# A change to a kernel

A Trainium2 kernel in Tile for eight cores. Each change is traced through the code before it is run; then its result is given, and at the end why.

## The inputs

From the reference program:

~~~python
D_MODEL = 2048
BATCH = 1
SEQ = 512
DEPTH = 1
N_MIXERS = 4
HEAD_DIM = 128
N_HEADS = D_MODEL // HEAD_DIM
D_FF = 4 * D_MODEL
EPS = 1e-6
NEG = -1e30
BIG = 1e4
CONV_WIDTH = 3
NSA_KV_GROUPS = 4
NSA_HPG = N_HEADS // NSA_KV_GROUPS
CMP_LEN = 32
CMP_STRIDE = 16
SEL_LEN = 64
SEL_TOPK = 16
WINDOW = 512
Q_BLOCK = 128
SEL_Q_CHUNK = 64
POOL_WINDOWS = (2, 4, 8, 16)
POOL_GROUP = D_MODEL // len(POOL_WINDOWS)
NSA_IN_WIDTH = N_HEADS * HEAD_DIM + 6 * NSA_KV_GROUPS * HEAD_DIM + 3 * N_HEADS
kernel_name = 'hybrid_interleaved_conv_nsa_pool_stickbreak'
_drawn_inputs = setup_float32
def setup_float32(seed: int = 0) -> dict:
    key = jax.random.key(0)
    ks = iter(jax.random.split(key, 32))
    f32 = jnp.float32
    D, dh, L = D_MODEL, HEAD_DIM, CMP_LEN
    nA, nB, nC, nD = (_n_layers_of(kd) for kd in range(N_MIXERS))
    def nrm(shape, fan_in, mult=1.0):
        return jax.random.normal(next(ks), shape, f32) * (mult * fan_in ** -0.5)
    def gain(shape):
        return 1.0 + 0.05 * jax.random.normal(next(ks), shape, f32)
    return {
        'x': jax.random.normal(next(ks), (BATCH, SEQ, D), f32),
        'mix_norm': gain((DEPTH, D)),
        'mlp_norm': gain((DEPTH, D)),
        'mlp_w1': nrm((DEPTH, D, D_FF), D),
        'mlp_w2': nrm((DEPTH, D_FF, D), D_FF),
        'conv_w_in': nrm((nA, D, 3 * D), D),
        'conv_w': nrm((nA, CONV_WIDTH, D), CONV_WIDTH),
        'conv_w_out': nrm((nA, D, D), D),
        'nsa_w_in': nrm((nB, D, NSA_IN_WIDTH), D),
        'nsa_q_gain': gain((nB, dh)),
        'nsa_k_gain': gain((nB, 3, dh)),
        'nsa_cmp_pos': 0.5 * jax.random.normal(next(ks), (nB, 2, L, dh), f32),
        'nsa_cmp_w1': nrm((nB, 2, L * dh, dh), L * dh),
        'nsa_cmp_w2': nrm((nB, 2, dh, dh), dh),
        'nsa_w_out': nrm((nB, N_HEADS * dh, D), N_HEADS * dh),
        'pool_w': nrm((nC, len(POOL_WINDOWS), POOL_GROUP, POOL_GROUP), POOL_GROUP),
        'pool_scale': gain((nC, D)),
        'sb_w_in': nrm((nD, D, 3 * N_HEADS * dh), D),
        'sb_q_gain': gain((nD, dh)),
        'sb_k_gain': gain((nD, dh)),
        'sb_w_out': nrm((nD, N_HEADS * dh, D), N_HEADS * dh),
    }
def setup_float32(seed=0):
    import zlib
    import numpy as np
    out = dict(_drawn_inputs(seed))
    spreads = {}
    factors = {}
    for name, (base, spread) in spreads.items():
        noise = np.random.default_rng([zlib.crc32(name.encode()), seed]).standard_normal(out[name].shape)
        drawn = base * np.exp(spread * noise) if base else spread * noise
        out[name] = jnp.asarray(drawn.astype(out[name].dtype))
    for name, factor in factors.items():
        out[name] = (out[name] * factor).astype(out[name].dtype)
    return out
def setup_inputs():
    return {k: jnp.asarray(v).astype(jnp.bfloat16) for k, v in setup_float32(0).items()}
~~~

## The kernel

This version passes the check below.

~~~python
from concourse import bass, mybir
from concourse.masks import make_identity
D, S, NCORE, FF = 2048, 512, 8, 8192
CH = D // NCORE
FC = FF // NCORE
KT = D // 128
H = S // 2
EPS = 1e-6
BF, F32 = mybir.dt.bfloat16, mybir.dt.float32
ALU = mybir.AluOpType
ACTF = mybir.ActivationFunctionType
ENG = mybir.EngineType
EVENS_ODDS = list(range(0, KT, 2)) + list(range(1, KT, 2))
CORES = ("core_a", "core_b", "hbm")
GROUPS = [list(range(8))]
def input_shard_spec():
    return {
        "conv_w_out": (None, None, CORES),
        "mlp_w1": (None, None, CORES),
        "mlp_w2": (None, None, CORES),
    }
def kernel(tc, ins, outs):
    nc = tc.nc
    out = outs[0]
    x = ins["x"][0]
    w_in = ins["conv_w_in"][0].rearrange("(k p) (j c) -> p k j c", p=128, j=3)
    w_out = ins["conv_w_out"][0].rearrange("(k p) c -> p k c", p=128)
    w1 = ins["mlp_w1"][0].rearrange("(k p) c -> p k c", p=128)
    w2 = ins["mlp_w2"][0].rearrange("(r f p) c -> p r f c", p=128, r=8)
    with (
        tc.tile_pool(name="const", bufs=1) as const,
        tc.tile_pool(name="wts", bufs=1) as wts,
        tc.tile_pool(name="act", bufs=1) as act,
        tc.tile_pool(name="big", bufs=8) as big,
        tc.tile_pool(name="mid", bufs=4) as mid,
        tc.tile_pool(name="tmp", bufs=2) as tmp,
        tc.tile_pool(name="ps", bufs=1, space=bass.MemoryType.PSUM) as ps,
        tc.manual_schedule(engines={ENG.PE, ENG.SP, ENG.Activation, ENG.DVE}),
    ):
        def bank(i, dt=F32):
            return ps.tile([128, 512 if dt == F32 else 1024], dt, tag=f"b{i}", name=f"b{i}")
        count = [0]
        def gather(dst, src):
            dst = dst[:]
            count[0] += 1
            with tc.collective(replica_groups=GROUPS, shared_outs=[dst], sems=1, stream=f"s{count[0] % 4}") as cc:
                (recv,) = cc.sems
                inc = cc.remote_dma_broadcast_einops(dst, src, remote_sem=recv, repeat="R p f -> S p R f")
                cc.wait_inc(recv, inc, acquire=[dst])
        local = [list(range(4)), list(range(2))]
        xr = [act.tile([128, 2, len(local[h]) * 128], BF, tag=f"s{2 - h}", name=f"xr{h}") for h in range(2)]
        xo = act.tile([128, 4, CH], BF, name="xo")
        grow = const.tile([KT, 128], BF, name="grow")
        rows = const.tile([4, 2 * 128], BF, name="rows")
        junk = const.tile([128, 512], BF, name="junk")
        nc.vector.memset(junk[:], 0.0)
        warm = const.tile([128, 2], F32, name="warm")
        nc.vector.memset(warm[:], 1.0)
        ident = const.tile([128, 128], BF, name="ident")
        make_identity(nc, ident[:])
        ones = const.tile([128, 1], BF, name="ones")
        nc.gpsimd.memset(ones[:], 1.0)
        xc = x.rearrange("(c p) d -> p c d", p=128)
        gain_rows = ins["mix_norm"][0].rearrange("(k p) -> k p", p=128)
        order = local[0] + [k for k in EVENS_ODDS if k not in local[0]]
        win = [big.tile([128, 4, 3, CH], BF, tag="big", name=f"win{g}") for g in range(4)]
        def wk(k, j, m):
            i = order.index(k)
            return win[i // 4][:, i % 4, j, m * 128 : (m + 1) * 128]
        def paced(dst, src, after):
            d = nc.sync.dma_start(dst, src)
            if after is not None:
                tc.add_manual_dep(d.ins, after.ins.name, mybir.DependencyInfo(mybir.DependencyClass.Sync, mybir.DependencyReason.DATA), reason="pace loads")
        def load_win(i, after=None, n=2):
            for i in range(i, i + n):
                paced(win[i // 4][:, i % 4], w_in[:, order[i], :, own], after)
        nc.scalar.dma_start(xr[0][:], xc[:, 0:2, 0 : len(local[0]) * 128])
        nc.scalar.dma_start(grow[:], gain_rows)
        nc.scalar.sqrt(warm[:], warm[:])
        pid = nc.sync.partition_id()
        own = bass.ds(pid * CH, CH)
        load_win(0, n=1)
        nc.sync.dma_start(xo[:, 0:2, :], xc[:, 0:2, own])
        load_win(1)
        nc.sync.dma_start(xr[1][:], xc[:, 2:4, 0 : len(local[1]) * 128])
        load_win(3)
        wo = wts.tile([128, KT, CH], BF, name="wo")
        w1s = wts.tile([128, KT, FC], BF, name="w1s")
        w2s = wts.tile([128, 8, 8, CH], BF, name="w2s")
        loads1 = [(w1s[:, k : k + 4, q : q + 256], w1[:, k : k + 4, q : q + 256]) for q in range(0, FC, 256) for k in range(0, KT, 4)]
        loads2 = loads1[12:] + [(w2s[:, f // 2, r : r + 4, :], w2[:, r : r + 4, f // 2, :]) for f in range(0, 16, 2) for r in (0, 4)]
        wps = bank(0)
        for _ in range(7):
            nc.tensor.matmul(wps[:], junk[:, 0:128], junk[:], start=True, stop=True)
        gains = const.tile([128, KT], F32, name="gains")
        pid_v = nc.vector.partition_id()
        own_gain = [gains[:, bass.ds(pid_v * 2 + m, 1)] for m in range(2)]
        vec = const.tile([128, 8], F32, name="vec")
        xL = [act.tile([128, len(local[h]), H], BF, tag=f"s{3 + h}", name=f"xL{h}") for h in range(2)]
        xT0 = [mid.tile([128, 8, H], BF, tag="mid", name=f"xT0{m}") for m in range(2)]
        xT1 = big.tile([128, KT, H], BF, tag="big", name="xT1")
        xT1v = xT1[:].rearrange("p (r m) t -> p r m t", r=8)
        xoT = act.tile([128, 2, 2, H], BF, name="xoT")
        xsh = act.tile([128, 2, 2, H], BF, tag="s0", name="xsh")
        rb = const.tile([128, S], F32, name="rb")
        rb2 = const.tile([128, S], F32, name="rb2")
        def rowcols(i, dst, src, n, times=1):
            vps = bank(i, BF)
            for m in range(times):
                nc.tensor.transpose(vps[:, m * n : (m + 1) * n], src[:, m * 128 : (m + 1) * 128], ident[0:n, 0:n])
            nc.vector.tensor_copy(dst[:, 0 : n * times], vps[:, 0 : n * times])
        def own_transposed(tps, h, m):
            for c in range(2):
                nc.tensor.transpose(tps[:, (2 * m + c) * 128 : (2 * m + c + 1) * 128], xo[:, 2 * h + c, m * 128 : (m + 1) * 128], ident[:])
        def own_evac(tps, h, m):
            ev = nc.vector.tensor_scalar(xsh[:, h, m, :], tps[:, m * H : (m + 1) * H], own_gain[m], None, ALU.mult)
            nc.scalar.copy(xoT[:, h, m, :], tps[:, m * H : (m + 1) * H])
            return ev
        rowcols(5, gains, grow, KT)
        def local_transposed(tps, src, ks):
            for i, k in enumerate(ks):
                for c in range(2):
                    nc.tensor.transpose(tps[:, (2 * i + c) * 128 : (2 * i + c + 1) * 128], src[:, c, k * 128 : (k + 1) * 128], ident[:])
        def local_evac(tps, h, ks):
            for i, k in enumerate(ks):
                piece = tps[:, i * H : (i + 1) * H]
                if k % 2 == 0:
                    nc.vector.tensor_scalar(xL[h][:, k, :], piece, gains[:, k : k + 1], None, ALU.mult)
                else:
                    nc.scalar.mul(xL[h][:, k, :], piece, gains[:, k : k + 1])
        pieces = [(6, local[0][0:1]), (7, local[0][1:2]), (3, local[0][2:])]
        tpl = [bank(i, BF) for i, ks in pieces]
        for tps, (_, ks) in zip(tpl, pieces):
            local_transposed(tps, xr[0], ks)
            local_evac(tps, 0, ks)
        own_act = bass.ds(nc.scalar.partition_id() * CH, CH)
        def xT(k):
            return xL[0][:, k, :] if k in local[0] else xT0[k % 2][:, k // 2, :]
        def shared_stats(sumsq, tag):
            st = const.tile([128, 8], BF, name=f"st{tag}")
            nc.vector.tensor_copy(st[:, 0:4], sumsq[:])
            nc.vector.tensor_tensor(st[:, 4:8], sumsq[:], st[:, 0:4], ALU.subtract)
            SS = const.tile([128, 8, 8], BF, name=f"SS{tag}")
            gather(SS, st[:])
            return SS
        def mean_eps(SS, tag):
            r = const.tile([128, 4], F32, name=f"r{tag}")
            nc.vector.tensor_reduce(r[:], SS[:].rearrange("p r (h c) -> p c r h", h=2), mybir.AxisListType.XY, ALU.add)
            nc.vector.tensor_scalar(r[:], r[:], 1.0 / D, EPS, ALU.mult, ALU.add)
            return r
        def share_sumsq():
            ss = const.tile([128, 4], F32, name="ss")
            for c in range(4):
                scr = tmp.tile([128, CH], BF, tag="scr", name="scr")
                nc.scalar.activation(scr[:], xo[:, c, :], ACTF.Square, accum_out=ss[:, c : c + 1])
            return shared_stats(ss, "x")
        def rstds(SSx):
            rstd = mean_eps(SSx, "x")
            nc.vector.reciprocal(rstd[:], rstd[:])
            nc.scalar.sqrt(rstd[:], rstd[:])
            hl = const.tile([128, 2, 4], BF, name="hl")
            nc.vector.tensor_copy(hl[:, 0, :], rstd[:])
            nc.vector.tensor_tensor(hl[:, 1, :], rstd[:], hl[:, 0, :], ALU.subtract)
            return hl
        def rstds_by_row(hl):
            rps = bank(7)
            for c in range(4):
                for i in range(2):
                    nc.tensor.matmul(rps[:, c * 128 : (c + 1) * 128], hl[:, i, c : c + 1].to_broadcast([128, 128]), ident[:], start=i == 0, stop=i == 1)
            nc.scalar.copy(rb[:], rps[:])
            for h in range(2):
                nc.vector.tensor_tensor(rb2[:, h * H : (h + 1) * H], rb[:, h * H : (h + 1) * H], rb[:, h * H : (h + 1) * H], ALU.mult)
        tap = lambda t, m: vec[:, 4 * m + t : 4 * m + t + 1]
        ysh = act.tile([128, 2, 2, H], BF, tag="s1", name="ysh")
        u = [act.tile([128, S + 2], F32, name=f"u{m}") for m in range(2)]
        for m in range(2):
            nc.vector.memset(u[m][:, 0:2], 0.0)
        Y = [[None, None], [None, None]]
        def conv(h, parts):
            a, b = h * H, (h + 1) * H
            ys = [tmp.tile([128, H], F32, name="y", tag="y") for _ in parts]
            now = lambda m: u[m][:, 2 + a : 2 + b]
            for m, pc, pv in parts:
                nc.vector.tensor_tensor(now(m), pc, rb2[:, a:b], ALU.mult)
            for m, pc, pv in parts:
                nc.vector.tensor_tensor(now(m), now(m), pv, ALU.mult)
            for (m, pc, pv), y in zip(parts, ys):
                nc.vector.tensor_scalar(y[:], now(m), tap(2, m), None, ALU.mult)
            for t in (1, 0):
                for (m, pc, pv), y in zip(parts, ys):
                    nc.vector.scalar_tensor_tensor(y[:], u[m][:, t + a : t + b], tap(t, m), y[:], ALU.mult, ALU.add)
            for y in ys:
                nc.vector.tensor_tensor(y[:], y[:], rb[:, a:b], ALU.mult)
            return ys
        def gate(h, m, y, pb):
            nc.vector.tensor_tensor(ysh[:, h, m, :], y[:], pb, ALU.mult)
            Y[h][m] = mid.tile([128, 8, H], BF, tag="mid", name=f"Y{h}{m}")
            gather(Y[h][m], ysh[:, h, m, :])
        accs = [[], []]
        def acc(h, m, j):
            if h == 1 and j == 0:
                return accs[1][2 + m][:, 0:H]
            return accs[h][2][:, m * H : (m + 1) * H] if j == 0 else accs[h][m][:, (j - 1) * H : j * H]
        def contract(h, k, src, first, last, groups):
            for m, j in groups:
                mm = nc.tensor.matmul(acc(h, m, j), wk(k, j, m), src, start=first and (j == 1 or (j == 0 and (m == 0 or h == 1))), stop=last and (j == 2 or (j == 0 and (m == 1 or h == 1))))
            return mm
        def share_own(m):
            tpo = bank(7 - m, BF)
            own_transposed(tpo, 0, m)
            ev = own_evac(tpo, 0, m)
            gather(xT0[m], xsh[:, 0, m, :])
            return ev
        groups = [(0, 1), (0, 2), (0, 0), (1, 1), (1, 2), (1, 0)]
        accs[0] = [bank(i) for i in range(3)]
        for i, k in enumerate(order):
            mm = contract(0, k, xT(k), i == 0, i == KT - 1, groups)
            if i == 0:
                ev = share_own(0)
                load_win(5, ev)
            if i == len(local[0]) - 2:
                tpl = bank(6, BF)
                local_transposed(tpl, xr[1], local[1])
                local_evac(tpl, 1, local[1])
            if i == len(local[0]) - 1:
                load_win(7, ev, n=3)
                accs[1] = [bank(i) for i in range(3, 6)]
                for k1 in local[1]:
                    mm = contract(1, k1, xL[1][:, k1, :], k1 == 0, False, groups[:5])
                    if k1 == 1:
                        ev = share_own(1)
                nc.sync.dma_start(xo[:, 2:4, :], xc[:, 2:4, own])
                load_win(10, ev)
                nc.scalar.dma_start(rows[0:3, :], ins["conv_w"][0, :, own_act])
                nc.scalar.dma_start(rows[3:4, :], ins["mlp_norm"][0:1, own_act])
                SSx = share_sumsq()
            if i == 4:
                load_win(12, mm)
            if i == 6:
                load_win(14, mm)
            if i == 10:
                tpo = bank(7, BF)
                for m in range(2):
                    own_transposed(tpo, 1, m)
                for m in range(2):
                    nc.vector.tensor_scalar(xsh[:, 1, m, :], tpo[:, m * H : (m + 1) * H], own_gain[m], None, ALU.mult)
                    gather(xT1v[:, :, m, :], xsh[:, 1, m, :])
                nc.scalar.copy(xoT[:, 1].rearrange("p m t -> p (m t)"), tpo[:, 0 : 2 * H])
                rowcols(6, vec, rows, 4, 2)
                hl = rstds(SSx)
            if 10 <= i < 14:
                q = slice(4 * i - 40, 4 * i - 36)
                paced(wo[:, q, :], w_out[:, q, :], mm)
        rstds_by_row(hl)
        ys = conv(0, [(m, acc(0, m, 1), acc(0, m, 2)) for m in range(2)])
        for m in range(2):
            gate(0, m, ys[m], acc(0, m, 0))
        n = 0
        rest = [k for k in EVENS_ODDS if k not in local[1]]
        for m, j in ((0, 1), (0, 2), (1, 1), (1, 2), (0, 0), (1, 0)):
            if (m, j) == (1, 0):
                accs[1].append(bank(2))
                rest += local[1]
            for i, k in enumerate(rest):
                mm = contract(1, k, xL[1][:, k, :] if k in local[1] else xT1[:, k, :], i == 0 and len(rest) == KT, i == len(rest) - 1, [(m, j)])
                if i % 7 == 6 and n < 10:
                    paced(*loads1[n], mm)
                    n += 1
            if j == 2:
                Y[1][m] = conv(1, [(m, acc(1, m, 1), acc(1, m, 2))])[0]
            if j == 0:
                gate(1, m, Y[1][m], acc(1, m, 0))
        x1T = act.tile([128, 2, S], BF, tag="s3", name="x1T")
        zsh = act.tile([128, 2, 2, H], BF, tag="s0", name="zsh")
        sq1 = act.tile([128, 2, 2, H], BF, tag="s2", name="sq1")
        Z = [[None, None], [None, None]]
        for h in range(2):
            for m in range(2):
                p = bank((6, 7, 0, 1)[2 * h + m])
                for mk in range(2):
                    for r in range(8):
                        mm = nc.tensor.matmul(p[:, 0:H], wo[:, 2 * r + mk, m * 128 : (m + 1) * 128], Y[h][mk][:, r, :], start=mk == 0 and r == 0, stop=mk == 1 and r == 7)
                    if h == 0 and n < 12:
                        paced(*loads1[n], mm)
                        n += 1
                t = tmp.tile([128, H], F32, name="t", tag="y")
                nc.vector.tensor_tensor(t[:], p[:, 0:H], xoT[:, h, m, :], ALU.add)
                nc.vector.tensor_scalar(zsh[:, h, m, :], t[:], vec[:, 4 * m + 3 : 4 * m + 4], None, ALU.mult)
                Z[h][m] = act.tile([128, 8, H], BF, name=f"Z{h}{m}")
                gather(Z[h][m], zsh[:, h, m, :])
                nc.scalar.copy(x1T[:, m, h * H : (h + 1) * H], t[:])
                nc.scalar.activation(sq1[:, h, m, :], t[:], ACTF.Square)
        def stats1():
            ssp = bank(4)
            for c in range(4):
                for m in range(2):
                    nc.tensor.matmul(ssp[:, c : c + 1], sq1[:, c // 2, m, (c % 2) * 128 : (c % 2 + 1) * 128], ones[:], start=m == 0, stop=m == 1)
            ssb = const.tile([128, 4], F32, name="ssb")
            nc.vector.tensor_copy(ssb[:], ssp[:, 0:4])
            SS.append(shared_stats(ssb, "1"))
        def by_token(c):
            tps = bank(5 + c % 2, BF)
            for m in range(2):
                nc.tensor.transpose(tps[:, m * 128 : (m + 1) * 128], x1T[:, m, c * 128 : (c + 1) * 128], ident[:])
            nc.vector.tensor_copy(x1[:, c, :], tps[:, 0:CH])
        SS = []
        x1 = act.tile([128, 4, CH], F32, name="x1")
        ash = act.tile([128, 2, 8, H], BF, name="ash")
        A = [[None] * 4 for _ in range(2)]
        n = 0
        for h in range(2):
            for f in range(8):
                p = bank((2, 3, 0, 1)[f % 4])
                for mk in range(2):
                    for r in range(8):
                        mm = nc.tensor.matmul(p[:, 0:H], w1s[:, 2 * r + mk, f * 128 : (f + 1) * 128], Z[h][mk][:, r, :], start=mk == 0 and r == 0, stop=mk == 1 and r == 7)
                for _ in range(2 if h == 0 and f < 4 else 1):
                    paced(*loads2[n], mm)
                    n += 1
                relu = tmp.tile([128, H], F32, name="relu", tag="y")
                nc.scalar.activation(relu[:], p[:, 0:H], ACTF.Relu)
                nc.vector.tensor_tensor(ash[:, h, f, :], relu[:], relu[:], ALU.mult)
                if h == 1 and f == 0:
                    stats1()
                if h == 1 and 2 <= f < 6:
                    by_token(f - 2)
                if f % 2:
                    A[h][f // 2] = big.tile([128, 8, 2 * H], BF, tag="big", name=f"A{h}{f}")
                    gather(A[h][f // 2], ash[:, h, f - 1 : f + 1, :].rearrange("p f t -> p (f t)"))
        r2 = mean_eps(SS[0], "1")
        nc.vector.reciprocal(r2[:], r2[:])
        osh = act.tile([128, 4, CH], BF, tag="s1", name="osh")
        b = 4
        for c in range(4):
            h, o = c // 2, (c % 2) * 128
            for lo, hi in ((0, 256),) if c < 3 else ((0, 192), (192, 256)):
                p = bank(b)
                b += 1
                for f in range(8):
                    for r in range(8):
                        nc.tensor.matmul(p[:, 0 : hi - lo], A[h][f // 2][:, r, (f % 2) * H + o : (f % 2) * H + o + 128], w2s[:, f, r, lo:hi], start=f == 0 and r == 0, stop=f == 7 and r == 7)
                b %= 8
                nc.vector.scalar_tensor_tensor(osh[:, c, lo:hi], p[:, 0 : hi - lo], r2[:, c : c + 1], x1[:, c, lo:hi], ALU.mult, ALU.add)
                if lo == 0:
                    O = mid.tile([128, 8, CH], BF, tag="mid", name=f"O{c}")
                gather(O[:, :, lo:hi], osh[:, c, lo:hi])
            nc.sync.dma_start(out[0, c * 128 : (c + 1) * 128, :].rearrange("p (r f) -> p r f", r=8), O[:])
~~~

## The check

Each version is built for the chip and then run in the instruction-level simulator with its race detector on. The run must end, and the outputs must be finite and agree with the reference within bounds. A version can fail by a data race, a semaphore race, a deadlock, NaN or inf, wrong values, a read of memory that it has not written, or a refusal by the build. The simulator fills memory that was never written with NaN and refuses most reads of bytes that still belong to an earlier tile. Tile gives a tile its slot at its first write; tiles of one tag take their slots in the order in which the code first writes them, while other ready work may be reordered; a deadlock over slots is found when the kernel is built. The race detector takes semaphore waits and drains, with what follows from them, as order. Queue order serves between TensorE's matmuls and transposes, except in the row-tile case below; on another engine it does not order a compute instruction's write after an earlier compute instruction's read, whatever the distance. It also counts as data races, when nothing orders them, two engines on one PSUM bank and 32-partition quadrant, reads included; two matmuls from different row tiles of one tiling mode into one bank and quadrant; and two Pool instructions in which different Q7 cores both read or both write the same 16 partitions, the cores being counted from each operand's start partition. A wait on an engine's compute instruction covers its earlier compute instructions. Most reads of SBUF or PSUM bytes last written under another tensor's name are refused, padding included.

## Change 1, to the kernel above

~~~diff
--- before.py
+++ after.py
@@ -47,7 +47,7 @@
                 (recv,) = cc.sems
                 inc = cc.remote_dma_broadcast_einops(dst, src, remote_sem=recv, repeat="R p f -> S p R f")
                 cc.wait_inc(recv, inc, acquire=[dst])
-        local = [list(range(4)), list(range(2))]
+        local = [list(range(4)), list(range(3))]
         xr = [act.tile([128, 2, len(local[h]) * 128], BF, tag=f"s{2 - h}", name=f"xr{h}") for h in range(2)]
         xo = act.tile([128, 4, CH], BF, name="xo")
         grow = const.tile([KT, 128], BF, name="grow")
~~~

### Trace

1. The diff has one hunk: `local` becomes `[list(range(4)), list(range(3))]`, so `local[1]` goes from [0, 1] to [0, 1, 2]. It reaches the shapes of `xr[1]` (tag s1) and `xL[1]` (tag s4), the DMA into `xr[1]`, bank 6 in the transposes, the early `contract(1, ...)` loop, the list `rest`, and the counter `n` that is stepped inside loops over `rest`.

2. Space. `xr[1]` is [128, 2, 384] BF, 1536 bytes per partition; tag s1 also holds `ysh` and `osh` at 2048, so its slot keeps its size. `xL[1]` is [128, 3, 256], 1536 bytes against 1024, alone on s4. Growth is 512 bytes.

3. Does the load fill the wider `xr[1]`? `xc[:, 2:4, 0 : len(local[1]) * 128]` gives 0:384, the same shape as the tile. Every byte is written.

4. Does the third piece fit bank 6? At i=2, c=1 the transpose writes columns 640:768 of a 1024-column BF bank. `local_evac` sends k=0 and k=2 to VectorE with `tensor_scalar` and k=1 to ScalarE; the Trainium skill's PSUM page makes a VectorE access beside a ScalarE access of one bank and quadrant a collision. Both engines read the same tile `tpl`, on which Tile serializes same-bank accesses of two engines. The later `share_own(1)` takes bank 6 after `tpl`'s three readers have been written in the code, so no slot cycle arises.

5. Accumulation for half 1. At outer i=3, k1 = 0, 1, 2 run over `groups[:5]` into banks 3, 4, 5. Weights for k1=2 are `win[0][:, 2]`, covered by `load_win(1)`. `start` fires only for k1=0: j=1 clears each of banks 3 and 4, and (0,0) clears bank 5; j=2 finds clear bits and overwrites. Later `rest` has 13 entries, 3 + 13 = 16. For (1,0), `rest += local[1]` makes 16, so `len(rest) == KT` holds and bank 2 gets its start. Sums are complete, each k once.

6. `xL[1][:, 2, :]` is read at k1=2 and again in (1,0); its writer is the VectorE piece of step 4. That closes.

7. Does `n` still reach its constants? The loop has `if i % 7 == 6 and n < 10: paced(*loads1[n], mm)`. With the old 14 entries, i=6 and i=13 fired in every group: five groups gave 10. With 13 entries i runs 0 to 12, so only i=6 fires. After (0,1), (0,2), (1,1), (1,2), (0,0) the count is 5. In (1,0), 16 entries give i=6 and i=13, so n=7.

8. The projection loop follows: `if h == 0 and n < 12:` fires once per m, twice in all: `loads1[7]` and `loads1[8]`, leaving n=9. For h=1 nothing fires. The old count went 10 to 12.

9. Is the remainder picked up elsewhere? `loads2 = loads1[12:] + ...` begins at entry 12, and `n = 0` is set again before the MLP loop, which issues `loads2[0..19]` (8 for the first four f, then 12 more). Entries 9, 10, 11 of `loads1` are issued by no line.

10. Which bytes are those? `loads1` runs q over 0, 256, 512, 768 with k over 0, 4, 8, 12 inside. Entry 8 is q=512, k=0; entries 9 to 11 are q=512 with k=4, 8, 12. So `w1s[:, 4:16, 512:768]` is never written. `w1s` is in pool `wts` with one buffer under its own name, and nothing else fills it.

11. Who reads them? In the MLP at h=0, f=4 uses columns 512:640 and f=5 uses 640:768. At f=4, mk=0, r=0 and r=1 read rows 0 and 2, which entry 8 wrote; r=2 reads `w1s[:, 4, 512:640]`, never written. The simulator's fill there is NaN, which would enter bank 2 and go on through Relu into `ash`. f=0 to 3 use entries 0 to 7, all issued, so this is the first bad read.

12. Weighing: capacity, banks and accumulation flags close. The missing three loads are fixed by the code on every schedule, and the first consequence is a matmul operand read from unwritten SBUF, with NaN following. The forecast is a read of never-written memory; a report phrased as NaN is the nearest alternative.

Verdict before the run: it reads memory that it has not written, or goes out of bounds (chance of passing: 3 in 100).

### Result

The version read memory that it had not written, or went out of bounds.

~~~text
concourse.bass_interp.WorkerFailure: Worker process crashed during simulation: 1 (exit code 1), 2 (exit code 1), 3 (exit code 1), 4 (exit code 1), 5 (exit code 1), 6 (exit code 1), 7 (exit code 1), 8 (exit code 1)
Worker 1 raised RuntimeError: Attempt to read data for sbuf tensor w1s_150 (id: 20) accessed memory that's uninitialized
(The other workers' errors are in this exception's `raised`, and on stderr.)
~~~

## Trying a fix

Steps 7 to 11 found it: `w1s_150` in the message is the tile `w1s`, of which `loads1[9]` to `loads1[11]` were never issued. The repair must return two paced loads to each 13-entry group; `i % 6 == 5` fires at 5 and 11.

~~~diff
--- before.py
+++ after.py
@@ -264,5 +264,5 @@
             for i, k in enumerate(rest):
                 mm = contract(1, k, xL[1][:, k, :] if k in local[1] else xT1[:, k, :], i == 0 and len(rest) == KT, i == len(rest) - 1, [(m, j)])
-                if i % 7 == 6 and n < 10:
+                if i % 6 == 5 and n < 10:
                     paced(*loads1[n], mm)
                     n += 1
~~~

Five groups of 13 entries now give n = 10, the cap keeps the 16-entry group from adding more, and the projection brings n to 12, where `loads2` takes over. The MLP loop still issues all 20 entries of `loads2`. No tile, bank or flag changes, and each load waits for a matmul earlier in the code. A fault in the new third piece could still have been hidden, but steps 2 to 6 and the recount find none. Chance of passing: 94 in 100.

The patched version passed the check.

The run confirms that the patched version has no unwritten read left and that the wider `local[1]` passes; it was not run on a chip. The patch cures the fault and keeps the whole change, with every load of `loads1` and `loads2` still paced. "The repair must return two paced loads to each 13-entry group" is too strong: `n` has to reach 12 before `loads2` takes over, and the projection loop, which now issues one load per m at `h == 0`, could be rewritten to issue the missing three as well.

## Why change 1 failed

The rule that decides the case comes from the check: a version can fail by a read of memory that it has not written, here a matmul operand. Before the change the 14 entries of `rest` protected these lines, since i=6 and i=13 both fired in each of five groups. That the read at h=0, f=4, r=2 is the one refused is likely, since the message names only the tensor. A chip would be harmed by the code alone: a quarter of the core's `w1s` columns, in 12 of 16 rows, would hold leftover SBUF bytes and give wrong results (not run).

The trace in hindsight. The forecast was right. Step 7 decided it by rerunning the counter with 13 entries, and steps 8 to 10 turned n=9 into three missing loads; both recount. Only the NaN that steps 11 and 12 see following into bank 2 did not come, because the read was refused first. That settles step 12's doubt between a refused read and a later NaN. Step 4's closing on bank 6 rested on Tile's same-bank serialization. The first run stopped on the missing loads, but the patched version kept the third piece and passed, with nothing reported against bank 6.

To carry over. When a change alters the length of a list, rerun every counter stepped by an `i % 7 == 6` style condition in loops over it, and check that it still reaches the index where the next batch of loads begins.
